# A change to a kernel

A Trainium2 kernel in Tile. Each change is traced through the code before it is run; then its result is given, and at the end why.

## The inputs

From the reference program:

~~~python
D_MODEL = 1024
BATCH = 1
SEQ = 1024
DEPTH = 2
DEC_BATCH = 1
DEC_SEQ = 64
PAST_LEN = 256
CHUNK = 64
N_MIXERS = 2
N_ATTN = (DEPTH + 1) // 2
N_HGRN = DEPTH // 2
N_HEADS = 16
N_KV = 4
HEAD_DIM = 64
GROUP = N_HEADS // N_KV
ROT_DIM = HEAD_DIM // 4
ROPE_THETA = 500000.0
WINDOW = 128
WIN_CHUNKS = WINDOW // CHUNK
Q_DIM = N_HEADS * HEAD_DIM
KV_DIM = N_KV * HEAD_DIM
HG_EXPAND = 128
HG_HEADS = D_MODEL // HG_EXPAND
HG_DK = HG_EXPAND
HG_DV = D_MODEL // HG_HEADS
HG_F = HG_HEADS * HG_DK
D_FF = 4 * D_MODEL
EPS = 1e-5
kernel_name = "hybrid_swa_sink_hgrn2_stream_step"
_drawn_inputs = setup_inputs
def setup_inputs(seed: int = 0) -> dict:
    key = jax.random.key(seed)
    ks = jax.random.split(key, 20)
    f32 = jnp.float32
    def nrm(k, shape, scale):
        return jax.random.normal(k, shape, f32) * scale
    cache_rows = min(WINDOW, PAST_LEN)
    return {
        "x_prompt": nrm(ks[0], (BATCH, SEQ, D_MODEL), 1.0),
        "x_sample": nrm(ks[1], (DEC_BATCH, DEC_SEQ, D_MODEL), 1.0),
        "cache_k": nrm(ks[2], (N_ATTN, DEC_BATCH, cache_rows, N_KV, HEAD_DIM), 1.0),
        "cache_v": nrm(ks[3], (N_ATTN, DEC_BATCH, cache_rows, N_KV, HEAD_DIM), 1.0),
        "state_s": nrm(ks[4], (N_HGRN, DEC_BATCH, HG_HEADS, HG_DK, HG_DV), 0.5),
        "mixer_norm": 1.0 + nrm(ks[5], (DEPTH, D_MODEL), 0.01),
        "mlp_norm": 1.0 + nrm(ks[6], (DEPTH, D_MODEL), 0.01),
        "attn_w_qkv": nrm(ks[7], (N_ATTN, D_MODEL, Q_DIM + 2 * KV_DIM), D_MODEL ** -0.5),
        "attn_w_o": nrm(ks[8], (N_ATTN, Q_DIM, D_MODEL), Q_DIM ** -0.5),
        "attn_sinks": nrm(ks[9], (N_ATTN, N_HEADS), 0.5),
        "hgrn_w_in": nrm(ks[10], (N_HGRN, D_MODEL, 2 * HG_F + 2 * D_MODEL), D_MODEL ** -0.5),
        "hgrn_lb": nrm(ks[11], (N_HGRN, HG_F), 1.0),
        "hgrn_out_norm": 1.0 + nrm(ks[12], (N_HGRN, HG_DV), 0.01),
        "hgrn_w_o": nrm(ks[13], (N_HGRN, D_MODEL, D_MODEL), D_MODEL ** -0.5),
        "mlp_w_up": nrm(ks[14], (DEPTH, D_MODEL, D_FF), D_MODEL ** -0.5),
        "mlp_w_down": nrm(ks[15], (DEPTH, D_FF, D_MODEL), D_FF ** -0.5),
        "final_norm": 1.0 + nrm(ks[16], (D_MODEL,), 0.01),
    }
def setup_inputs(seed=0):
    import zlib
    import numpy as np
    out = dict(_drawn_inputs(seed))
    spreads = {}
    factors = {'state_s': 7.595,
     'mixer_norm': 5.296,
     'mlp_norm': 4.599,
     'attn_sinks': 8.0,
     'hgrn_out_norm': 8.0,
     'final_norm': 5.687}
    for name, (base, spread) in spreads.items():
        noise = np.random.default_rng([zlib.crc32(name.encode()), seed]).standard_normal(out[name].shape)
        drawn = base * np.exp(spread * noise) if base else spread * noise
        out[name] = __import__('jax').numpy.asarray(drawn.astype(out[name].dtype))
    for name, factor in factors.items():
        out[name] = (out[name] * factor).astype(out[name].dtype)
    return out
~~~

## The kernel

This version passes the check below. Parts that the changes do not touch are left out, as marked.

~~~python
import math
from contextlib import ExitStack
import concourse.bass as bass
import concourse.tile as tile
from concourse import mybir
from concourse.masks import make_identity
F32 = mybir.dt.float32
F32R = mybir.dt.float32r
U8 = mybir.dt.uint8
BF16 = mybir.dt.bfloat16
AF = mybir.ActivationFunctionType
ALU = mybir.AluOpType
AX = mybir.AxisListType
PSUM = bass.MemoryType.PSUM
P = 128
D = 1024
KT = D // P
TP = 1024
TS = 64
T = TP + TS
CH64 = ((0, 384), (384, 384), (768, 320))
CH3 = ((0, 364), (364, 362), (726, 362))
CHF = ((0, 416), (416, 416), (832, 256))
CH4 = ((0, 272), (272, 272), (544, 272), (816, 272))
TH = T // 2
GROUPS = (4, 8, 6, 8, 6)
NH = 16
NKV = 4
HD = 64
NF = 32
EPS = 1e-5
NLEV = 5
NA = 6
NB = 6
class Trunk:
    def __init__(self, ctx, tc, A, O):
        self.ctx, self.tc, self.nc, self.A, self.O = ctx, tc, tc.nc, A, O
        nc = self.nc
        self.cp = ctx.enter_context(tc.tile_pool(name="const", bufs=1))
        self.wp = ctx.enter_context(tc.tile_pool(name="weights", bufs=2))
# ... lines 41 to 43 left out
        self.xp = [None] * 4
        self.xh = [cp.tile([P, T], F32R, name=f"xh{k}") for k in range(KT)]
        self.xl = [cp.tile([P, T], F32R, name=f"xl{k}") for k in range(KT)]
        self.ident = cp.tile([P, P], F32, name="ident")
        self.ones = cp.tile([P, P], F32, name="ones")
        self.eps = cp.tile([P, 1], F32, name="eps")
        self.gains = cp.tile([P, 5, KT], F32, name="gains")
        nc.sync.dma_start(self.gains[:], A["gains"])
    def new_norm(self):
        self.due = {0, 1, 2}
        self.ss = self.rstd = self.cp.tile([P, T], F32, name="ss", tag="ss")
    def pair(self, p, dt=F32):
        return self.cp.tile([P, 2, T], dt, name=f"pair{p}", tag=f"pair{p}")
    def x(self, k):
        return self.xp[k // 2][:, k % 2, :]
    def consts(self):
        nc = self.nc
        make_identity(nc, self.ident[:])
        nc.vector.memset(self.ones[:], 1.0)
        nc.vector.memset(self.eps[:], EPS)
    def weight(self, src, n=8, into=None):
        w = []
        into = into or self.wtiles()
        for a in range(0, n, 4):
            b = min(4, n - a)
            raw = self.raw()
            self.queue.dma_start(raw[:, :b, :], src[:, a:a + b, :])
            w += self.parts(raw[:, :b, :], [t[:, a:a + b, :] for t in into])
        return w
    def raw(self):
        return self.wp.tile([P, 4, P], F32, name="raw", tag="raw", bufs=3)
    def wtiles(self):
        self.half = None
        return [self.wp.tile([P, 8, P], F32R, name=f"w{t}", tag=f"w{t}", bufs=2) for t in ("hi", "lo")]
    def parts(self, raw, into=None):
        nc = self.nc
        n = raw.shape[1]
        if into is None:
            if self.half:
                ts, a, self.half = self.half, 4, None
            else:
                ts, a = self.wtiles(), 0
                self.half = ts
            into = [t[:, a:a + n, :] for t in ts]
        hi, lo = into
        nc.scalar.copy(hi, raw)
        nc.vector.tensor_sub(lo, raw, hi.bitcast(F32))
        return [(hi[:, k, :], lo[:, k, :]) for k in range(n)]
    def product(self, w, ins, c, ps=None):
        nc = self.nc
        s, n = self.CH[c]
        ps = ps or self.bank()
        last = len(ins) - 1
        for i, ((wh, wl), (ih, il)) in enumerate(zip(w, ins)):
            nc.tensor.matmul(ps[:, :n], wh, ih[:, s:s + n], start=i == 0, stop=False)
            nc.tensor.matmul(ps[:, :n], wh, il[:, s:s + n], start=False, stop=False)
            nc.tensor.matmul(ps[:, :n], wl, ih[:, s:s + n], start=False, stop=i == last)
        return ps[:, :n], s, n
    def scaled(self, c, bank=None):
        if c in self.due:
            self.due.remove(c)
            self.norm_scale(c, bank([P, 512]) if bank else self.bank())
    def banks(self, ctx, name, n):
        self.mm = ctx.enter_context(self.tc.tile_pool(name=name, bufs=n, space=PSUM))
    def bank(self):
        return self.mm.tile([P, 512], F32, name="mm", tag="mm")
    def xin(self):
        return [(self.xh[k], self.xl[k]) for k in range(KT)]
    def scale_part(self, gi, k, c):
        nc = self.nc
        s, n = self.CH[c]
        x = self.x(k)[:, s:s + n]
        g = self.gains[:, gi, k:k + 1]
        nc.scalar.activation(self.xh[k][:, s:s + n], x, AF.Copy, scale=g)
        nc.vector.scalar_tensor_tensor(self.xl[k][:, s:s + n], x, g, self.xh[k][:, s:s + n].bitcast(F32),
                                       ALU.mult, ALU.subtract)
    def square_part(self, k, c, sq=None, engine=None):
        nc = self.nc
        s, n = self.CH[c]
        x = self.x(k)[:, s:s + n]
        if k == 0:
            nc.scalar.activation(self.ss[:, s:s + n], x, AF.Square)
        else:
            sq = sq or self.small(n, k % 2)
            nc.scalar.activation(sq[:, :n], x, AF.Square)
            return (engine or nc.vector).tensor_add(self.ss[:, s:s + n], self.ss[:, s:s + n], sq[:, :n])
    def small(self, n, i):
        if n <= 8:
            return self.wp.tile([P, 8], F32, name="s", tag=f"s{i}", bufs=1)
        if n <= 384:
            return self.wp.tile([P, 384], F32, name="n", tag=f"n{i}", bufs=1)
        return self.big.tile([P, 512], F32, name="m", tag=f"m{i}", bufs=1)
    def inv_root(self, out, ps, n, dim):
        nc = self.nc
        v, y = self.small(n, 0), self.small(n, 1)
        nc.scalar.activation(out, ps, AF.Ln, bias=self.eps[:, 0:1], scale=1.0 / dim)
        nc.vector.tensor_scalar(v[:, :n], ps, 1.0 / dim, EPS, ALU.mult, ALU.add)
        nc.scalar.activation(out, out, AF.Exp, scale=-0.5)
        nc.scalar.activation(y[:, :n], out, AF.Square)
        nc.vector.tensor_mul(y[:, :n], y[:, :n], v[:, :n])
        nc.vector.tensor_scalar(y[:, :n], y[:, :n], -0.5, 1.5, ALU.mult, ALU.add)
        nc.vector.tensor_mul(out, out, y[:, :n])
    def norm_scale(self, c, ps):
        nc = self.nc
        s, n = self.CH[c]
        nc.tensor.matmul(ps[:, :n], self.ones[:], self.ss[:, s:s + n], start=True, stop=True)
        self.inv_root(self.rstd[:, s:s + n], ps[:, :n], n, D)
    def split(self, k, c):
        nc = self.nc
        s, n = self.CH[c]
        nc.scalar.copy(self.xh[k][:, s:s + n], self.x(k)[:, s:s + n])
        nc.vector.tensor_sub(self.xl[k][:, s:s + n], self.x(k)[:, s:s + n], self.xh[k][:, s:s + n].bitcast(F32))
    def attention(self):
        nc, tc, A, O = self.nc, self.tc, self.A, self.O
        with ExitStack() as ctx:
            ap = ctx.enter_context(tc.tile_pool(name="attn", bufs=1))
            self.CH = CH64
            self.banks(ctx, "mmA", 3)
            psA = ctx.enter_context(tc.tile_pool(name="psA", bufs=1, space=PSUM))
# ... lines 163 to 172 left out
            vt = ap.tile([P, 2, T], F32, name="vt", tag="qs", bufs=2)
            ps = []
            for c in range(3):
                for k in range(KT):
                    self.scale_part(0, k, c)
                for t in range(2):
                    b = psA.tile([P, 512], F32, name="v", tag=("sc", "pt")[c - 1], bufs=2) if c else None
                    ps.append(self.product(wv[t], self.xin(), c, b)[0])
            for c in range(3):
                for k in range(KT):
                    self.square_part(k, c, k and ap.tile([P, 384], F32, name="sq", tag=f"t{k % 2}", bufs=3))
# ... lines 184 to 187 left out
            sink = ap.tile([P, 8], F32, name="sink")
            nsink = ap.tile([P, 8], F32, name="nsink")
# ... lines 190 to 197 left out
            vtok = ap.tile([P, 10, 256], F32, name="vtok")
            nc.vector.memset(vtok[0:64, 9, :], 0.0)
            nc.sync.dma_start(vtok[:, 8, :], A["cache_v"])
            ptts = self.cp.tile([P, T], F32, name="ptts", tag="ss")
            ptts = [ptts[:, 384 * u:384 * u + 384].rearrange("p (n t) -> p n t", t=P) for u in range(2)]
            pbuf = [ap.tile([P, 2, 384], F32, name=f"p{i}") for i in range(2)]
            vone = [ap.tile([P, 2, 64], F32, name=f"vone{i}") for i in range(3)]
            for t in pbuf + vone:
                nc.gpsimd.memset(t[:], 0.0)
            def values(t):
                nc.sync.dma_start(O["v"][t], vt[:, t, TP - 128:T])
                for b in range(0, 9, 4):
                    pt = psA.tile([P, 4, P], F32, name="pt", tag="pt", bufs=2)
                    if b < 8:
                        for i in range(4):
                            nc.tensor.transpose(pt[:, i, :], vt[:, t, (b + i) * P:(b + i + 1) * P], self.ident[:])
                        nc.scalar.copy(vtok[:, b:b + 4, t * P:(t + 1) * P], pt[:])
                    else:
                        nc.tensor.transpose(pt[:, 0, :], vt[:, t, T - P:T], self.ident[:])
                        nc.scalar.copy(vtok[64:, 9, t * P:(t + 1) * P], pt[64:, 0, :])
            kd = [ap.tile([P, 1216], F32, name=f"kd{g}") for g in range(NKV)]
            for g in range(NKV):
                nc.sync.dma_start(kd[g][:, T:], A["cache_k"][g])
            def rope(pa, pb, place):
                wa, wb = self.weight(A["w_qkv"][pa]), self.weight(A["w_qkv"][pb])
                for c in range(3):
                    ps, s, n = self.product(wa, self.xin(), c)
                    t0 = ap.tile([P, 384], F32, name="t0", tag="t0", bufs=3)[:, :n]
                    t1 = ap.tile([P, 384], F32, name="t1", tag="t1", bufs=3)[:, :n]
# ... lines 227 to 230 left out
                    for half, (u, tab_, op) in enumerate(((t0, sr, ALU.subtract), (t1, cr, ALU.add))):
                        t2 = ap.tile([P, 384], F32, name="t2", tag="t2", bufs=2)[:, :n]
# ... lines 233 to 235 left out
                    yield
            def place_k(half, u, s, n):
                for j in range(NKV):
                    src = u[32 * j:32 * j + 32, :]
                    for r in (32 * half, 64 + 32 * half):
                        (nc.gpsimd if r < 64 else nc.sync).dma_start(kd[j][r:r + 32, s:s + n], src)
                if s + n == T:
                    nc.sync.dma_start(O["k"][half], u[:, TP - 128 - s:n])
# ... lines 244 to 246 left out
            def q_group(g, qs):
                qs.append(ap.tile([P, 17, 2, 64], F32, name="qs", tag="qs", bufs=2))
                def place_q(half, u, s, n):
                    for j in range(4):
                        src = u[32 * j:32 * j + 32, :].rearrange("p (c t) -> p c t", t=64)
                        r = 64 * (j // 2) + 32 * half
                        dst = qs[0][r:r + 32, s // 64:(s + n) // 64, j % 2, :]
                        (nc.gpsimd if g == 0 and r >= 64 else nc.sync).dma_start(dst, src)
                yield from rope(4 + 2 * g, 5 + 2 * g, place_q)
            def heads(g, qs):
                o = self.xp[g] = self.pair(g)
                def scores(m):
# ... lines 259 to 265 left out
                    nmax = ap.tile([P, 2, 2], F32, name="nmax", tag="nmax", bufs=3)
                    den = ap.tile([P, 2, 2], F32, name="den", tag="den", bufs=3)
                    es = ap.tile([P, 2, 2], F32, name="es", tag="es", bufs=3)
                    ps = [psA.tile([P, 2, 256], F32, name="sc", tag="sc", bufs=2) for u in range(2)]
# ... lines 270 to 299 left out
                def values_(m, cs, ni, nu, den, pb):
                    kts = range(0 if 0 < m < 8 else 1, 3)
                    for u in range(2):
                        pt = psA.tile([P, 4, P], F32, name="pt", tag="pt", bufs=2)
# ... lines 304 to 306 left out
                    po = psA.tile([P, 2, 2, 128], F32, name="po", tag="po")
                    dv = slice(g * 64, g * 64 + 64)
                    for u in range(2):
                        def term(kt, out, v, start, stop):
                            nc.tensor.matmul(out, ptts[u][:, kt, :], v, start=start, stop=stop)
# ... lines 312 to 321 left out
                    ob = ap.tile([P, 4, 64], F32, name="ob", tag="ob")
# ... lines 323 to 325 left out
                    pq = psA.tile([P, 4, 128], F32, name="pq", tag="po")
# ... lines 327 to 339 left out
            def drain(g):
                for _ in g:
                    pass
            def mixed(main, fill, num):
                acc = 0.0
                for _ in main:
                    acc += num
                    while acc >= 1.0:
                        acc -= 1.0
                        next(fill, None)
                drain(fill)
# ... lines 351 to 357 left out
            self.queue = nc.sync
    def mix_out(self, wa, res, na):
        nc = self.nc
        def take(p):
            for k in (2 * p, 2 * p + 1):
                for c in range(3):
                    self.split(k, c)
            self.xp[p] = self.pair(p)
            nc.sync.dma_start(self.xp[p][:], res[:, 2 * p:2 * p + 2, :])
# ... lines 367 to 374 left out
        take(3)
    def mix_acc(self, w, ins, d, c):
        ps, s, n = self.product(w, ins, c)
        self.nc.vector.tensor_add(self.x(d)[:, s:s + n], self.x(d)[:, s:s + n], ps)
    def mix_rest(self, wa, wb, op, na):
        self.new_norm()
        ins = self.xin()
        def squares(k):
            for c in range(len(self.CH)):
                self.square_part(k, c)
        self.CH = CH64
        for d in range(6):
            if d >= na:
                w = self.weight(wa[d])
            elif d % 4 == 0:
                w = self.weight(wb[:, 2 * d:min(2 * na, 2 * d + 8), :], min(8, 2 * (na - d)))
            for c in range(3):
                if d < na:
                    self.mix_acc(w[2 * (d % 4):2 * (d % 4) + 2], ins[6:], d, c)
                else:
                    self.mix_acc(w, ins, d, c)
            squares(d)
            if d % 2:
                op.b11(d // 2)
                op.t24(d // 2)
        ws = [self.weight(wa[d]) for d in (6, 7)]
        self.CH = CH4
        for c in range(4):
            for d in (6, 7):
                self.mix_acc(ws[d - 6], ins, d, c)
        for j in range(2):
            for d in (6, 7):
                for c in (2 * j, 2 * j + 1):
                    self.square_part(d, c)
            if j == 0:
                for p in range(3):
                    op.b12(p)
                op.b11(3)
                op.b12(3)
        for p in range(3):
            op.t3(p)
    def recurrence(self):
        nc, tc, A, O = self.nc, self.tc, self.A, self.O
        with ExitStack() as ctx:
            hp = ctx.enter_context(tc.tile_pool(name="hgrn", bufs=1))
            self.CH = CH64
            self.banks(ctx, "mmB", 3)
            pb = ctx.enter_context(tc.tile_pool(name="psB", bufs=4, space=PSUM))
            def bank(shape):
                return pb.tile(shape, F32, name="pb", tag="pb")
            lb = hp.tile([P, 8], F32, name="lb")
            om = hp.tile([P, 8], F32, name="om")
            on = hp.tile([P, 1], F32, name="on")
            masks = hp.tile([P, 512], U8, name="masks")
            reset = hp.tile([P, T], BF16, name="reset")
            mf = hp.tile([P, 512], F32, name="mf", tag="tmp", bufs=2)
# ... lines 431 to 444 left out
            sct = [hp.tile([P, 9, P], F32, name=f"sct{i}") for i in range(1)]
            for t in sct:
                nc.gpsimd.memset(t[:], 0.0)
            for p in range(4):
                nc.sync.dma_start(self.xd[:, 2 * p:2 * p + 2, :], self.xp[p][:])
                self.xp[p] = None
            def sig(out, z, sign):
                nc.scalar.activation(out, z, AF.Exp, scale=-sign)
                nc.scalar.activation(out, out, AF.Ln, bias=1.0)
                nc.scalar.activation(out, out, AF.Exp, scale=-1.0)
            def proj(piece):
                w = self.weight(A["w_in"][piece])
                z = hp.tile([P, T], F32, name="z", tag="z", bufs=3)
# ... lines 458 to 467 left out
            def tmp():
                return hp.tile([P, T], F32, name="tmp", tag="tmp", bufs=2)
            def gates(h):
                r = {}
                z = proj(8 + h)
                r["f"] = f = hp.tile([P, T], F32, name="f", tag="f")
                bk = self.pair(3) if h % 2 else hp.tile([P, 2, T], F32, name="bk", tag="bk")
# ... lines 475 to 484 left out
                r["q"] = q = hp.tile([P, 9, 192], F32, name="q", tag="q", bufs=2)
# ... lines 486 to 494 left out
                r["v"] = v = hp.tile([P, 9, P], F32, name="v", tag="v", bufs=2)
                for b0 in range(0, 9, 4):
                    pt = pb.tile([P, 4, P], F32, name="pv", tag="pv", bufs=1)
# ... lines 498 to 505 left out
            def gate(h):
                z = proj(24 + h)
                t = tmp()
                sig(t[:], z[:], 1.0)
                nc.vector.scalar_tensor_tensor(z[:], z[:], on[:, 0:1], t[:], ALU.mult, ALU.mult)
                return z
            def mix(h, r):
# ... lines 513 to 567 left out
                eb = hp.tile([P, 17], F32, name="eb", tag="eb", bufs=2)
# ... lines 569 to 590 left out
                kt = hp.tile([P, 9, P], F32, name="kt", tag="kt", bufs=1)
# ... lines 592 to 600 left out
                st = hp.tile([P, 11, P], F32, name="st", tag="st", bufs=1)
# ... lines 602 to 618 left out
            def tail(h, sc, v, q, st, g):
                p = h // 2
                if h % 2 == 0:
                    self.xp[p] = self.pair(p) if h < 6 else hp.tile([P, 2, T], F32, name="o", tag="bk")
                ov = self.x(h)
                for b0 in range(0, 9, 3):
                    po = bank([P, 3, P])
                    q2 = hp.tile([P, 3], F32, name="hss", tag="hss", bufs=2)
# ... lines 627 to 629 left out
                    for i in range(3):
# ... lines 631 to 637 left out
                        sq = self.wp.tile([P, 384], F32, name="hsq", tag="n1", bufs=1)[:, :P]
                        nc.scalar.activation(sq[r_, :], po[r_, i, :], AF.Square, accum_out=q2[r_, i:i + 1])
                    rs = hp.tile([P, 3], F32, name="hrs", tag="hrs", bufs=2)
                    self.inv_root(rs[:], q2[:], 3, P)
                    on_ = self.wp.tile([P, 384], F32, name="hon", tag="n0", bufs=1).rearrange("p (n t) -> p n t", t=P)
# ... lines 643 to 658 left out
    def operands(self, gi, ep, up):
        nc = self.nc
        eh, el = ([ep.tile([P, T], F32R, name=f"e{t}{i}", tag=f"e{t}{i}") for i in range(6)] for t in "hl")
        B = {}
        for p in range(4):
            B["b11", p] = eh[p], el[p], 0
            B["t2", p] = eh[p], el[p], 1
            B["t4", p] = eh[4 + p // 2], el[4 + p // 2], p % 2
            B["t3", p] = self.xh[p], self.xl[p], 0
            B["b21", p] = self.xh[p], self.xl[p], 1
            B["t1", p] = B["b12", p] = self.xh[4 + p], self.xl[4 + p], 0
            B["b22", p] = self.xh[4 + p], self.xl[4 + p], 1
        B = {k: (h[:, TH * i:TH * i + TH], l[:, TH * i:TH * i + TH]) for k, (h, l, i) in B.items()}
        d1 = [None] * 4
        def tt():
            return up.tile([P, TH], F32, name="tt", tag="tt", bufs=3)[:]
        def quarter(p, i, j):
            return self.xp[p][:, i, TH * j:TH * j + TH], self.gains[:, gi, 2 * p + i:2 * p + i + 1]
        def scaled(dst, x, g):
            hi, lo = dst
            nc.scalar.activation(hi, x, AF.Copy, scale=g)
            nc.vector.scalar_tensor_tensor(lo, x, g, hi.bitcast(F32), ALU.mult, ALU.subtract)
        def split(dst, x):
            hi, lo = dst
            nc.scalar.copy(hi, x)
            nc.vector.tensor_sub(lo, x, hi.bitcast(F32))
        class Ops:
            def __getitem__(_, k):
                return B[k]
            def b11(_, p):
                scaled(B["b11", p], *quarter(p, 0, 0))
            def b12(_, p):
                scaled(B["b12", p], *quarter(p, 0, 1))
            def odd(_, p):
                scaled(B["b21", p], *quarter(p, 1, 0))
                scaled(B["b22", p], *quarter(p, 1, 1))
            def t1(_, p):
                scaled(B["t1", p], d1[p], quarter(p, 0, 0)[1])
            def t24(_, p):
                (x21, gb), (x22, _b), ga = quarter(p, 1, 0), quarter(p, 1, 1), quarter(p, 0, 0)[1]
                d1[p] = up.tile([P, TH], F32, name="d1", tag="d1", bufs=4)[:]
                nc.vector.tensor_sub(d1[p], quarter(p, 0, 1)[0], quarter(p, 0, 0)[0])
                g22, t2, t4 = tt(), tt(), tt()
                nc.scalar.activation(g22, x22, AF.Copy, scale=gb)
                nc.vector.scalar_tensor_tensor(t2, d1[p], ga, g22, ALU.mult, ALU.subtract)
                split(B["t2", p], t2)
                nc.vector.scalar_tensor_tensor(t4, x21, gb, t2, ALU.mult, ALU.add)
                split(B["t4", p], t4)
            def t3(_, p):
                (x12, ga), (x22, gb) = quarter(p, 0, 1), quarter(p, 1, 1)
                g22, t3 = tt(), tt()
                nc.scalar.activation(g22, x22, AF.Copy, scale=gb)
                nc.vector.scalar_tensor_tensor(t3, x12, ga, g22, ALU.mult, ALU.subtract)
                split(B["t3", p], t3)
        return Ops()
    def up(self, ctx, layer, op, up):
        nc = self.nc
        pu = ctx.enter_context(self.tc.tile_pool(name=f"pu{layer}", bufs=4, space=PSUM))
        def acc():
            return pu.tile([P, 2, 512], F32, name="pu", tag="pu")[:, :, :TH // 2]
        def cols(t):
            return t.rearrange("p (c n) -> p c n", c=2)
        turn, work = {}, []
        def room(name):
            i = turn[name] = turn.get(name, -1) + 1
            if name == "y":
                return work[i // 4 % 2][:, i % 4, :]
            j = 2 * ("s1", "s2", "s3", "c").index(name) + i % 2
            return work[2 + j // 4][:, j % 4, :]
        def norm(j, ps):
            out = self.rstd[:, TH * j:TH * j + TH]
            for c in range(2):
                nc.tensor.matmul(ps[:, c, :], self.ones[:], cols(out)[:, c, :], start=True, stop=True)
            v, y = (up.tile([P, TH], F32, name="tt", tag="tt", bufs=3)[:] for i in range(2))
            nc.vector.tensor_scalar(cols(v), ps, 1.0 / D, EPS, ALU.mult, ALU.add)
            nc.scalar.activation(out, v, AF.Ln)
            nc.scalar.activation(out, out, AF.Exp, scale=-0.5)
            nc.scalar.activation(y, out, AF.Square)
            nc.vector.tensor_mul(y, y, v)
            nc.vector.tensor_scalar(y, y, -0.5, 1.5, ALU.mult, ALU.add)
            nc.vector.tensor_mul(out, out, y)
        def whole(t, ps, i):
            w = self.parts(raw(t, i, self.wp))
            for p in range(4):
                for j in range(2):
                    for c in range(2):
                        for n, (x, y) in enumerate(((0, 0), (0, 1), (1, 0))):
                            nc.tensor.matmul(ps[j][:, c, :], w[p][x], cols(op[f"b{i + 1}{j + 1}", p][y])[:, c, :],
                                             start=i == p == n == 0, stop=i == 1 and p == 3 and n == 2)
        def raw(t, i, pool):
            r = self.raw() if pool is self.wp else pool.tile([P, 4, P], F32, name="raw", tag="raw", bufs=2)
            nc.sync.dma_start(r[:], self.A["w_up"][layer, t, i])
            return r[:]
        def mul(ps, w, name, more=False):
            for p in range(4):
                (wh, wl), (ih, il) = w[p], op[name, p]
                for c in range(2):
                    for i, (a, b) in enumerate(((wh, ih), (wh, il), (wl, ih))):
                        nc.tensor.matmul(ps[:, c, :], a, cols(b)[:, c, :], start=not more and p == i == 0,
                                         stop=p == 3 and i == 2, skip_group_check=True)
        def finish(t, j, a):
            y = room("y")
            r = self.rstd[:, TH * j:TH * j + TH]
            nc.vector.scalar_tensor_tensor(cols(y), a, 0.0, cols(r), ALU.max, ALU.mult)
            nc.scalar.activation(y, y, AF.Square)
            nc.gpsimd.dma_start(self.yk[layer][t, :, TH * j:TH * j + TH], y)
        def plus(name, ps, b):
            t = cols(room(name))
            nc.vector.tensor_tensor(t, ps, b, ALU.add)
            return t
        pn = [acc(), acc()]
        ps = [acc(), acc()]
        whole(0, ps, 0)
        self.half = None
# ... lines 773 to 777 left out
        ps = [ps, [acc(), acc()]]
# ... lines 779 to 784 left out
        for p in range(4):
            nc.sync.dma_start(self.xk[layer][:, 2 * p:2 * p + 2, :], self.xp[p][:])
        work += [self.pair(p).rearrange("p a (b n) -> p (a b) n", b=2) for p in range(4)]
        self.xp = [None] * 4
        for t in range(2):
            for j in range(2):
                finish(t, j, ps[t][j])
        def diff(tag, n, f, a, b):
            if tag == "q":
                t = up.tile([P, 4, P], F32, name=tag, tag=tag, bufs=n)[:]
            else:
                t = up.tile([P, TH], F32, name=tag, tag=tag, bufs=n)[:, :4 * P].rearrange("p (k n) -> p k n", k=4)
            f(t, a, b)
            return t
        add, sub = nc.vector.tensor_add, nc.vector.tensor_sub
        for m in range(1, NF // 2):
            ta, tb = 2 * m, 2 * m + 1
            a11 = raw(ta, 0, self.wp)
            b1, b2, b3, b4 = (acc() for i in range(4))
# ... lines 804 to 812 left out
            mul(b3, self.parts(q3), "t3")
            s3 = plus("s3", b3, s2)
            mul(b4, self.parts(q1), "t1")
            finish(tb, 1, plus("c", b4, s3))
            a12 = raw(ta, 1, up)
            mul(b1, self.parts(a12), "b21", True)
            finish(ta, 0, b1)
            mul(b3, self.parts(a22), "t4", True)
            finish(tb, 0, plus("c", b3, s2))
            q4 = diff("tt", 3, add, a12, q2)
            mul(b4, self.parts(q4), "b22", True)
            finish(ta, 1, plus("c", b4, s2))
    def down(self, ctx, layer, final, ep):
        nc, tc, A = self.nc, self.tc, self.A
        self.banks(ctx, f"pd{layer}", 8)
        hp = ctx.enter_context(tc.tile_pool(name=f"down{layer}", bufs=1))
        self.CH = CH3
        def hidden(t, hh, hl):
            y = hl[:].bitcast(F32)
            nc.gpsimd.dma_start(y, self.yk[layer][t])
            nc.scalar.copy(hh[:], y)
            nc.vector.tensor_sub(hl[:], y, hh[:].bitcast(F32))
            return hh, hl
        def normed(c, ks):
            s, n = self.CH[c]
            for k in ks:
                y = hp.tile([P, 416], F32, name="y", tag="y", bufs=4)
                nc.vector.scalar_tensor_tensor(y[:, :n], self.x(k)[:, s:s + n], self.gains[:, 4, k:k + 1],
                                               self.rstd[:, s:s + n], ALU.mult, ALU.mult)
                nc.sync.dma_start(self.O["y"][:, k, s:s + n], y[:, :n])
        k0 = 0
        for g, n in enumerate(GROUPS):
            last = g == len(GROUPS) - 1
            hs = []
            for i in range(n):
                if g % 2:
                    h = self.xh[i], self.xl[i]
                else:
                    h = (ep.tile([P, T], F32R, name=f"e{t}{i}", tag=f"e{t}{i}") for t in "hl")
                hs.append(hidden(k0 + i, *h))
            if not g:
                self.xp = [self.pair(p) for p in range(4)]
                for p in range(4):
                    nc.sync.dma_start(self.xp[p][:], self.xk[layer][:, 2 * p:2 * p + 2, :])
            if last:
                self.new_norm()
            def part(d, into=None):
                return self.weight(A["w_down"][layer, d, :, k0:k0 + n, :], n, into)
            if last and final:
                self.CH, self.big = CHF, hp
                order = (6, 7, 0, 1, 2, 3, 4, 5)
                ws = {d: part(d, [t[i][:, :n * P].rearrange("p (n t) -> p n t", t=P) for t in (self.xh, self.xl)])
                      for d, i in zip(range(KT), order)}
                for c in range(3):
                    for d in range(KT):
                        self.mix_acc(ws[d], hs, d, c)
                        done = self.square_part(d, c)
                        if c and d == 2:
                            self.scaled(c - 1)
                            normed(c - 1, (range(KT), range(3))[c - 1])
                self.scaled(2)
                with tc.issue_after(done.ins):
                    normed(1, range(3, KT))
                    normed(2, range(KT))
                return
            for d in range(KT):
                w = part(d)
                for c in range(3):
                    self.mix_acc(w, hs, d, c)
                if last:
                    for c in range(3):
                        self.scale_part(2, d, c)
                        if d:
                            self.square_part(d - 1, c)
            k0 += n
        for c in range(3):
            self.square_part(KT - 1, c)
    def mlp(self, layer, wa, wb, na, final):
        tc = self.tc
        with ExitStack() as ctx:
            ep = ctx.enter_context(tc.tile_pool(name=f"mlp{layer}", bufs=1))
            with ExitStack() as c2:
                up = c2.enter_context(tc.tile_pool(name=f"up{layer}", bufs=1))
                with ExitStack() as c3:
                    self.banks(c3, f"mr{layer}", 8)
                    op = self.operands(1 + 2 * layer, ep, up)
                    self.mix_rest(wa, wb, op, na)
                with ExitStack() as c3:
                    self.up(c3, layer, op, up)
            with ExitStack() as c2:
                self.down(c2, layer, final, ep)
    def run(self):
        A = self.A
        self.attention()
        self.mlp(0, A["w_oa"], A["w_ob"], NA, False)
        self.recurrence()
        self.mlp(1, A["hw_oa"], A["hw_ob"], NB, True)
_PERM = list(range(0, 8)) + list(range(16, 40)) + list(range(8, 16)) + list(range(40, 64))
def _masks():
    import numpy as np
    m = np.zeros((P, 512), np.float32)
    s = np.arange(P)
    for lev in range(NLEV + 1):
        h = 32 >> lev
        for c in range(64):
            seg = c // h
            m[:, lev * 64 + c] = (s // (2 * h) == seg) & (s % (2 * h) < h)
    m[:, 384:] = np.eye(P)
    return m
def _rope():
    import numpy as np
    pos = np.concatenate([np.arange(TP), 256 + np.arange(TS)]).astype(np.float32)
    inv = (500000.0 ** (-(np.arange(8, dtype=np.float64) * 2.0) / 16.0)).astype(np.float32)
    ang = (pos[:, None] * inv[None, :]).astype(np.float32).astype(np.float64)
    c = np.ones((32, T), np.float32)
    s = np.zeros((32, T), np.float32)
    c[:8] = np.cos(ang).T
    s[:8] = np.sin(ang).T
    return np.stack([np.tile(c, (4, 1)), np.tile(s, (4, 1))], axis=1)
def _pieces(w, cols):
    import numpy as np
    w = w[:, cols]
    k, n = w.shape
    return np.ascontiguousarray(w.reshape(k // P, P, n // P, P).transpose(2, 1, 0, 3))
def _wo(w, na):
    import numpy as np
    p = w.reshape(KT, P, KT, P).transpose(2, 1, 0, 3)
    b = p[:na, :, 6:, :].transpose(1, 0, 2, 3).reshape(P, 2 * na, P)
    return np.ascontiguousarray(p), np.ascontiguousarray(b)
def layout(i):
# ... lines 943 to 947 left out
    for part in (0, 1):
        cols += [1024 + 64 * j + d for j in range(NKV) for d in _PERM[32 * part:32 * part + 32]]
    for g in range(NKV):
        for part in (0, 1):
# ... lines 952 to 958 left out
    a["hw_oa"], a["hw_ob"] = _wo(i["hgrn_w_o"][0], NB)
    a["w_in"] = _pieces(i["hgrn_w_in"][0], slice(None))
    a["w_up"] = i["mlp_w_up"].reshape(2, 4, 2, P, NF, P).transpose(0, 4, 2, 3, 1, 5)
    a["w_down"] = i["mlp_w_down"].reshape(2, NF, P, KT, P).transpose(0, 3, 2, 1, 4)
    a["gains"] = np.stack([i["mixer_norm"][0], i["mlp_norm"][0], i["mixer_norm"][1], i["mlp_norm"][1],
                           i["final_norm"]]).reshape(5, KT, P).transpose(2, 0, 1)
    a["sinks"] = np.repeat(i["attn_sinks"][0].reshape(8, 2).T, 64, axis=0)
    ck = i["cache_k"][0, 0][:, :, _PERM].transpose(1, 2, 0)
# ... lines 967 to 975 left out
OUTS = {"y": (P, KT, T), "k": (2, P, 192), "v": (2, P, 192), "s": (8, P, 2, P), "tail": (2, 64, 256)}
def restore(r):
# ... lines 978 to 987 left out
    return (c(y[None, :TP]), c(y[None, TP:]), c(k[None, None, :128]), c(v[None, None, :128]), c(s[0][None, None]),
            c(ks[None, None]), c(vs[None, None]), c(s[1][None, None]))
def build(tc, A, O, xd, xk, yk):
    nc = tc.nc
    with ExitStack() as ctx:
        t = Trunk(ctx, tc, A, O)
        t.xd, t.xk, t.yk = xd, xk, yk
        t.nc.gpsimd.dma_start(O["tail"], A["tail"])
        t.run()
def kernel(**inputs):
# ... lines 998 to 1002 left out
    A = {k: nc.dram_tensor("in_" + k, a.shape, mybir.dt.from_np(a.dtype), kind="ExternalInput").ap()
         for k, a in arrays.items()}
    O = {k: nc.dram_tensor("out_" + k, s, F32, kind="ExternalOutput").ap() for k, s in OUTS.items()}
    xd = nc.dram_tensor("x_keep", (P, KT, T), F32, kind="Internal").ap()
    xk = [nc.dram_tensor(f"x_mlp{l}", (P, KT, T), F32, kind="Internal").ap() for l in range(2)]
    yk = [nc.dram_tensor(f"y_mlp{l}", (NF, P, T), F32, kind="Internal").ap() for l in range(2)]
    with tile.TileContext(nc, schedule_with_timeline_sim=True) as tc:
        build(tc, A, O, xd, xk, yk)
    r = run_bass_kernel_spmd(nc, [{"in_" + k: a for k, a in arrays.items()}], core_ids=[0])
    return restore({k: r.results[0]["out_" + k] for k in OUTS})
~~~

## The check

Each version is built for the chip and then run in the instruction-level simulator with its race detector on. The run must end, and the outputs must be finite and agree with the reference within bounds. A version can fail by a data race, a semaphore race, a deadlock, NaN or inf, wrong values, a read of memory that it has not written, or a refusal by the build. The simulator fills memory that was never written with NaN and refuses most reads of bytes that still belong to an earlier tile. Tile gives a tile its slot at its first write; tiles of one tag take their slots in the order in which the code first writes them, while other ready work may be reordered; a deadlock over slots is found when the kernel is built. The race detector takes semaphore waits and drains, with what follows from them, as order. Queue order serves between TensorE's matmuls and transposes, except in the row-tile case below; on another engine it does not order a compute instruction's write after an earlier compute instruction's read, whatever the distance. It also counts as data races, when nothing orders them, two engines on one PSUM bank and 32-partition quadrant, reads included; two matmuls from different row tiles of one tiling mode into one bank and quadrant; and two Pool instructions in which different Q7 cores both read or both write the same 16 partitions, the cores being counted from each operand's start partition. A wait on an engine's compute instruction covers its earlier compute instructions. Most reads of SBUF or PSUM bytes last written under another tensor's name are refused, padding included.

## Change 1, to the kernel above

~~~diff
--- before.py
+++ after.py
@@ -23,7 +23,15 @@
 CHF = ((0, 416), (416, 416), (832, 256))
 CH4 = ((0, 272), (272, 272), (544, 272), (816, 272))
 TH = T // 2
-GROUPS = (4, 8, 6, 8, 6)
+PRODS = (
+    (((1, 0), "+", (1, 1)), "b11", ((1, 0, "+"), (1, 1, "-")), ("e0", "e2", "x0", "x2")),
+    (((1, 1),), "b21-b11", ((1, 0, "+"), (0, 0, "+")), ("e4", "x4", "x6", "x0")),
+    (((0, 1), "-", (1, 1)), "b21+b22", ((0, 0, "+"),), ("e0", "e2", "x2", "x4")),
+    (((0, 0), "+", (0, 1)), "b22", ((0, 0, "-"), (0, 1, "+")), ("e4", "x0", "x6", "x2")),
+    (((0, 0), "+", (1, 1)), "b11+b22", ((0, 0, "+"), (1, 1, "+")), ("e0", "e2", "x4", "e4")),
+    (((0, 0),), "b12-b22", ((0, 1, "+"), (1, 1, "+")), ("x0", "x2", "x6", "x4")),
+    (((1, 0), "-", (0, 0)), "b11+b12", ((1, 1, "+"),), ("e0", "e2", "e4", "x0")),
+)
 NH = 16
 NKV = 4
 HD = 64
@@ -658,7 +666,8 @@
                 pass
     def operands(self, gi, ep, up):
         nc = self.nc
-        eh, el = ([ep.tile([P, T], F32R, name=f"e{t}{i}", tag=f"e{t}{i}") for i in range(6)] for t in "hl")
+        eh, el = self.eh, self.el = [[ep.tile([P, T], F32R, name=f"e{t}{i}", tag=f"e{t}{i}") for i in range(6)]
+                                     for t in "hl"]
         B = {}
         for p in range(4):
             B["b11", p] = eh[p], el[p], 0
@@ -711,11 +720,11 @@
                 nc.vector.scalar_tensor_tensor(t3, x12, ga, g22, ALU.mult, ALU.subtract)
                 split(B["t3", p], t3)
         return Ops()
-    def up(self, ctx, layer, op, up):
-        nc = self.nc
-        pu = ctx.enter_context(self.tc.tile_pool(name=f"pu{layer}", bufs=4, space=PSUM))
-        def acc():
-            return pu.tile([P, 2, 512], F32, name="pu", tag="pu")[:, :, :TH // 2]
+    def keep(self, layer, name, p, t):
+        i = [n for _, n, _, _ in PRODS].index(name)
+        self.nc.gpsimd.dma_start(self.yk[layer][i, p // 2, :, p % 2, :], t)
+    def up(self, layer, op, up, acc):
+        nc = self.nc
         def cols(t):
             return t.rearrange("p (c n) -> p c n", c=2)
         turn, work = {}, []
@@ -761,7 +770,11 @@
             r = self.rstd[:, TH * j:TH * j + TH]
             nc.vector.scalar_tensor_tensor(cols(y), a, 0.0, cols(r), ALU.max, ALU.mult)
             nc.scalar.activation(y, y, AF.Square)
-            nc.gpsimd.dma_start(self.yk[layer][t, :, TH * j:TH * j + TH], y)
+            return y
+        def mixed(p, f, na, a, sign, nb, b):
+            t = up.tile([P, TH], F32, name="d1", tag="d1", bufs=4)[:]
+            f(t, a, b)
+            self.keep(layer, na + sign + nb, p, t)
         def plus(name, ps, b):
             t = cols(room(name))
             nc.vector.tensor_tensor(t, ps, b, ALU.add)
@@ -769,7 +782,6 @@
         pn = [acc(), acc()]
         ps = [acc(), acc()]
         whole(0, ps, 0)
-        self.half = None
         for p in range(4):
             op.odd(p)
         for j in range(2):
@@ -786,9 +798,15 @@
             nc.sync.dma_start(self.xk[layer][:, 2 * p:2 * p + 2, :], self.xp[p][:])
         work += [self.pair(p).rearrange("p a (b n) -> p (a b) n", b=2) for p in range(4)]
         self.xp = [None] * 4
-        for t in range(2):
-            for j in range(2):
-                finish(t, j, ps[t][j])
+        (y11, y12), (y21, y22) = ([finish(t, j, ps[t][j]) for j in range(2)] for t in range(2))
+        add, sub = nc.vector.tensor_add, nc.vector.tensor_sub
+        self.keep(layer, "b11", 0, y11)
+        self.keep(layer, "b22", 0, y22)
+        mixed(0, add, "b11", y11, "+", "b22", y22)
+        mixed(0, sub, "b21", y21, "-", "b11", y11)
+        mixed(0, add, "b21", y21, "+", "b22", y22)
+        mixed(0, sub, "b12", y12, "-", "b22", y22)
+        mixed(0, add, "b11", y11, "+", "b12", y12)
         def diff(tag, n, f, a, b):
             if tag == "q":
                 t = up.tile([P, 4, P], F32, name=tag, tag=tag, bufs=n)[:]
@@ -796,7 +814,6 @@
                 t = up.tile([P, TH], F32, name=tag, tag=tag, bufs=n)[:, :4 * P].rearrange("p (k n) -> p k n", k=4)
             f(t, a, b)
             return t
-        add, sub = nc.vector.tensor_add, nc.vector.tensor_sub
         for m in range(1, NF // 2):
             ta, tb = 2 * m, 2 * m + 1
             a11 = raw(ta, 0, self.wp)
@@ -813,80 +830,146 @@
             mul(b3, self.parts(q3), "t3")
             s3 = plus("s3", b3, s2)
             mul(b4, self.parts(q1), "t1")
-            finish(tb, 1, plus("c", b4, s3))
+            y22 = finish(tb, 1, plus("c", b4, s3))
+            self.keep(layer, "b22", m, y22)
             a12 = raw(ta, 1, up)
             mul(b1, self.parts(a12), "b21", True)
-            finish(ta, 0, b1)
+            y11 = finish(ta, 0, b1)
+            self.keep(layer, "b11", m, y11)
+            mixed(m, add, "b11", y11, "+", "b22", y22)
             mul(b3, self.parts(a22), "t4", True)
-            finish(tb, 0, plus("c", b3, s2))
+            y21 = finish(tb, 0, plus("c", b3, s2))
+            mixed(m, sub, "b21", y21, "-", "b11", y11)
+            mixed(m, add, "b21", y21, "+", "b22", y22)
             q4 = diff("tt", 3, add, a12, q2)
             mul(b4, self.parts(q4), "b22", True)
-            finish(ta, 1, plus("c", b4, s2))
-    def down(self, ctx, layer, final, ep):
+            y12 = finish(ta, 1, plus("c", b4, s2))
+            mixed(m, sub, "b12", y12, "-", "b22", y22)
+            mixed(m, add, "b11", y11, "+", "b12", y12)
+    def down(self, layer, final, hp, acc):
         nc, tc, A = self.nc, self.tc, self.A
-        self.banks(ctx, f"pd{layer}", 8)
-        hp = ctx.enter_context(tc.tile_pool(name=f"down{layer}", bufs=1))
-        self.CH = CH3
-        def hidden(t, hh, hl):
-            y = hl[:].bitcast(F32)
-            nc.gpsimd.dma_start(y, self.yk[layer][t])
-            nc.scalar.copy(hh[:], y)
-            nc.vector.tensor_sub(hl[:], y, hh[:].bitcast(F32))
-            return hh, hl
+        self.CH = CH4
+        def pair_of(slot):
+            i = int(slot[1])
+            return [(self.eh, self.el) if slot[0] == "e" else (self.xh, self.xl)][0], (i, i + 1)
+        def load(j, i):
+            (hs, ls), n = pair_of(PRODS[j][3][i])
+            for q, k in enumerate(n):
+                y = ls[k][:].bitcast(F32)
+                nc.gpsimd.dma_start(y, self.yk[layer][j, 2 * i + q].rearrange("p a n -> p (a n)"))
+                nc.scalar.copy(hs[k][:], y)
+                nc.vector.tensor_sub(ls[k][:], y, hs[k][:].bitcast(F32))
+        def raw(m, block, i, own):
+            r = self.raw() if own else hp.tile([P, 4, P], F32, name="raw", tag="raw", bufs=3)
+            nc.sync.dma_start(r[:], A["w_down"][layer, 2 * m + block[0], :, block[1], 4 * i:4 * i + 4, :])
+            return r[:]
+        def weights(a, m, i):
+            r = raw(m, a[0], i, True)
+            if len(a) > 1:
+                q = hp.tile([P, 4, P], F32, name="q", tag="q", bufs=2)[:]
+                nc.vector.tensor_tensor(q, r, raw(m, a[2], i, False), ALU.add if a[1] == "+" else ALU.subtract)
+                r = q
+            return self.parts(r)
+        def mul(ps, w, j, i, cs, first, last):
+            (hs, ls), n = pair_of(PRODS[j][3][i])
+            for k in range(4):
+                t, o = n[k // 2], TH * (k % 2)
+                for c in cs:
+                    s = slice(o + TH // 2 * c, o + TH // 2 * c + TH // 2)
+                    for x, (a, b) in enumerate(((0, hs), (0, ls), (1, hs))):
+                        done = nc.tensor.matmul(ps[:, c, :], w[k][a], b[t][:, s], start=first and k == x == 0,
+                                                stop=last and k == 3 and x == 2)
+            return done
+        def evacuate(ps, m, outs, cs=(0, 1)):
+            n = TH // 2
+            for r, h, f in outs:
+                for t, u in [(self.xp[m][:, r, TH * h:TH * h + TH].rearrange("p (c n) -> p c n", c=2), ps)] \
+                        if len(cs) == 2 else [(self.xp[m][:, r, TH * h + n * c:TH * h + n * c + n], ps[:, c, :]) for c in cs]:
+                    nc.vector.tensor_tensor(t, t, u, ALU.add if f == "+" else ALU.subtract)
+        def scale(k, cs):
+            if not final:
+                for c in cs:
+                    self.scale_part(2, k, c)
+        def square(k, cs):
+            for c in cs:
+                done = self.square_part(k, c)
+            return done
         def normed(c, ks):
             s, n = self.CH[c]
             for k in ks:
-                y = hp.tile([P, 416], F32, name="y", tag="y", bufs=4)
+                y = hp.tile([P, 272], F32, name="y", tag="y", bufs=6)
                 nc.vector.scalar_tensor_tensor(y[:, :n], self.x(k)[:, s:s + n], self.gains[:, 4, k:k + 1],
                                                self.rstd[:, s:s + n], ALU.mult, ALU.mult)
                 nc.sync.dma_start(self.O["y"][:, k, s:s + n], y[:, :n])
-        k0 = 0
-        for g, n in enumerate(GROUPS):
-            last = g == len(GROUPS) - 1
-            hs = []
-            for i in range(n):
-                if g % 2:
-                    h = self.xh[i], self.xl[i]
-                else:
-                    h = (ep.tile([P, T], F32R, name=f"e{t}{i}", tag=f"e{t}{i}") for t in "hl")
-                hs.append(hidden(k0 + i, *h))
-            if not g:
-                self.xp = [self.pair(p) for p in range(4)]
-                for p in range(4):
-                    nc.sync.dma_start(self.xp[p][:], self.xk[layer][:, 2 * p:2 * p + 2, :])
-            if last:
+        def norm(c):
+            self.norm_scale(c, acc()[:, 0, :])
+        H0, H1 = (0, 1), (2, 3)
+        self.xp = [None] * 4
+        for i in range(4):
+            load(0, i)
+        done = None
+        for j, (a, name, outs, slots) in enumerate(PRODS):
+            end = j == len(PRODS) - 1
+            for m in range(4):
+                order = list(range(4))
+                if m == 3:
+                    i = 3 if end else slots.index(PRODS[j + 1][3][3])
+                    order = [i] + [k for k in order if k != i]
+                ps = acc()
+                if end and final and m == 3:
+                    w = {i: weights(a, m, i) for i in order}
+                    for c in range(2):
+                        for i in order:
+                            mul(ps, w[i], j, i, (c,), i == order[0], i == order[-1])
+                        evacuate(ps, m, outs, (c,))
+                        done = square(7, (2 + c,))
+                        if c == 0:
+                            norm(2)
+                            normed(2, range(3))
+                    norm(3)
+                    with tc.issue_after(done.ins):
+                        normed(2, range(3, KT))
+                        normed(3, range(KT))
+                    return
+                for i in order:
+                    last = mul(ps, weights(a, m, i), j, i, (0, 1), i == order[0], i == order[-1])
+                    if end and m == 3 and i == order[0]:
+                        for k in (0, 1):
+                            scale(k, H0)
+                        scale(0, H1)
+                        scale(1, H1)
+                if j == 0:
+                    self.xp[m] = self.pair(m)
+                    if done:
+                        with tc.issue_after(done.ins):
+                            nc.sync.dma_start(self.xp[m][:], self.xk[layer][:, 2 * m:2 * m + 2, :])
+                    else:
+                        nc.sync.dma_start(self.xp[m][:], self.xk[layer][:, 2 * m:2 * m + 2, :])
+                done = last
+                evacuate(ps, m, outs)
+                if not end and m < 3:
+                    load(j + 1, m)
+                if j == 5:
+                    square(2 * m, H1)
+                if end:
+                    square(2 * m + 1, H1)
+                    if m in (1, 2):
+                        scale(2 * m + 1, H1)
+                    if final and m < 2:
+                        norm(m)
+                        normed(m, range(KT))
+            if not end:
+                load(j + 1, 3)
+            if j == 4:
                 self.new_norm()
-            def part(d, into=None):
-                return self.weight(A["w_down"][layer, d, :, k0:k0 + n, :], n, into)
-            if last and final:
-                self.CH, self.big = CHF, hp
-                order = (6, 7, 0, 1, 2, 3, 4, 5)
-                ws = {d: part(d, [t[i][:, :n * P].rearrange("p (n t) -> p n t", t=P) for t in (self.xh, self.xl)])
-                      for d, i in zip(range(KT), order)}
-                for c in range(3):
-                    for d in range(KT):
-                        self.mix_acc(ws[d], hs, d, c)
-                        done = self.square_part(d, c)
-                        if c and d == 2:
-                            self.scaled(c - 1)
-                            normed(c - 1, (range(KT), range(3))[c - 1])
-                self.scaled(2)
-                with tc.issue_after(done.ins):
-                    normed(1, range(3, KT))
-                    normed(2, range(KT))
-                return
-            for d in range(KT):
-                w = part(d)
-                for c in range(3):
-                    self.mix_acc(w, hs, d, c)
-                if last:
-                    for c in range(3):
-                        self.scale_part(2, d, c)
-                        if d:
-                            self.square_part(d - 1, c)
-            k0 += n
-        for c in range(3):
-            self.square_part(KT - 1, c)
+                for k in range(KT):
+                    square(k, H0)
+            if j == 5:
+                for k in range(2, KT):
+                    scale(k, H0)
+                for k in (2, 4, 6):
+                    scale(k, H1)
+        scale(7, H1)
     def mlp(self, layer, wa, wb, na, final):
         tc = self.tc
         with ExitStack() as ctx:
@@ -897,10 +980,13 @@
                     self.banks(c3, f"mr{layer}", 8)
                     op = self.operands(1 + 2 * layer, ep, up)
                     self.mix_rest(wa, wb, op, na)
-                with ExitStack() as c3:
-                    self.up(c3, layer, op, up)
+                pu = ctx.enter_context(tc.tile_pool(name=f"pu{layer}", bufs=4, space=PSUM))
+                def acc():
+                    return pu.tile([P, 2, 512], F32, name="pu", tag="pu")[:, :, :TH // 2]
+                self.up(layer, op, up, acc)
             with ExitStack() as c2:
-                self.down(c2, layer, final, ep)
+                hp = c2.enter_context(tc.tile_pool(name=f"down{layer}", bufs=1))
+                self.down(layer, final, hp, acc)
     def run(self):
         A = self.A
         self.attention()
@@ -959,7 +1045,7 @@
     a["hw_oa"], a["hw_ob"] = _wo(i["hgrn_w_o"][0], NB)
     a["w_in"] = _pieces(i["hgrn_w_in"][0], slice(None))
     a["w_up"] = i["mlp_w_up"].reshape(2, 4, 2, P, NF, P).transpose(0, 4, 2, 3, 1, 5)
-    a["w_down"] = i["mlp_w_down"].reshape(2, NF, P, KT, P).transpose(0, 3, 2, 1, 4)
+    a["w_down"] = i["mlp_w_down"].reshape(2, NF // 2, 2, P, KT, P).transpose(0, 4, 3, 2, 1, 5)
     a["gains"] = np.stack([i["mixer_norm"][0], i["mlp_norm"][0], i["mixer_norm"][1], i["mlp_norm"][1],
                            i["final_norm"]]).reshape(5, KT, P).transpose(2, 0, 1)
     a["sinks"] = np.repeat(i["attn_sinks"][0].reshape(8, 2).T, 64, axis=0)
@@ -1005,7 +1091,7 @@
     O = {k: nc.dram_tensor("out_" + k, s, F32, kind="ExternalOutput").ap() for k, s in OUTS.items()}
     xd = nc.dram_tensor("x_keep", (P, KT, T), F32, kind="Internal").ap()
     xk = [nc.dram_tensor(f"x_mlp{l}", (P, KT, T), F32, kind="Internal").ap() for l in range(2)]
-    yk = [nc.dram_tensor(f"y_mlp{l}", (NF, P, T), F32, kind="Internal").ap() for l in range(2)]
+    yk = [nc.dram_tensor(f"y_mlp{l}", (7, NF // 4, P, 2, TH), F32, kind="Internal").ap() for l in range(2)]
     with tile.TileContext(nc, schedule_with_timeline_sim=True) as tc:
         build(tc, A, O, xd, xk, yk)
     r = run_bass_kernel_spmd(nc, [{"in_" + k: a for k, a in arrays.items()}], core_ids=[0])
~~~

### Trace

**Step 1, the diff in order.**
- `GROUPS` becomes `PRODS`: seven products, each with weight blocks, a hidden name, output signs and four operand slots.
- `operands` keeps the e tiles as `self.eh, self.el`.
- `keep` is new and writes `yk[layer][i, p // 2, :, p % 2, :]`. `up` takes `acc` from outside.
- `finish` returns `y`; `mixed` takes tag `d1` (bufs 4) and stores sums.
- `self.half = None` after `whole(0, ps, 0)` goes. The m loop gains `keep` and `mixed` calls.
- `down` is rewritten: CH4 chunks, tags `raw` (3), `q` (2), `y` (6), accumulators from `acc()`, in-place `xp` updates.
- `mlp` opens `pu` for both halves. The `w_down` layout and `yk` shape change.

**Step 2, the algebra.** Do the signs rebuild C = A·B? Block (r, s) is output tile `2 * m + r` and hidden parity s. Products in code order are (A21+A22)B11, A22(B21-B11), (A12-A22)(B21+B22), (A11+A12)B22, (A11+A22)(B11+B22), A11(B12-B22), (A21-A11)(B11+B12).
- C11 takes +1, +2, -3, +4 (counted from 0).
- C21 takes +0, +1. C12 takes +3, +5.
- C22 takes -0, +4, +5, +6.

These are Strassen's sums. In `up`, `finish(ta, 0)` is y11, `finish(ta, 1)` y12, `finish(tb, 0)` y21 and `finish(tb, 1)` y22. All seven `keep` names occur in PRODS, for p = 0 and for m = 1 to 15.

**Step 3, layouts.** `w_down` reshapes to (2, 16, 2, 128, 8, 128) and is transposed to (layer, d, p, parity, m, n). `[layer, 2m+block[0], :, block[1], 4i:4i+4, :]` is therefore [128, 4, 128], matching `r`. `yk` is (7, 8, 128, 2, 544). `load(j, i)` reads entries 2i and 2i+1, flattened to 1088 columns. In `mul`, k = 3 takes `n[1]` and offset 544, which is p = 4i+3: entry 2i+1, part 1. The indices agree.

**Step 4, operand slots.** Does `load(j + 1, m)`, emitted for m < 3, overwrite an operand that product j still needs?
- j=0 uses e0 e2 x0 x2; the first three loads go to e4 x4 x6.
- j=1 uses e4 x4 x6 x0; loads go to e0 e2 x2.
- j=2 uses e0 e2 x2 x4; loads go to e4 x0 x6.
- j=3 uses e4 x0 x6 x2; loads go to e0 e2 x4.
- j=4 uses e0 e2 x4 e4; loads go to x0 x2 x6.
- j=5 uses x0 x2 x6 x4; loads go to e0 e2 e4.

The fourth load reuses a live slot, but `load(j + 1, 3)` is emitted after the m loop. `order` only puts that slot's matmuls first at m = 3, and every `slots.index` lookup finds its slot. The reads come first in the code, so Tile orders each write after them.

**Step 5, y lifetimes and `d1`.** `room("y")` turns through eight places. One m takes four, and y22 is last read after the fourth `finish` of the same m, so nothing is overwritten early. `d1` also held operand differences, last read by `op.t1`. That call is on left-out lines, but `quarter` indexes `self.xp[p]`, so it must precede `self.xp = [None] * 4`, which precedes `mixed(0, ...)`. The four slots are then free to turn over behind their DMAs.

**Step 6, PSUM.** `pu` has 4 × 2 banks = 8, opened after `mr` closes. `ps[:, c, :]` holds 272 columns of one bank. `start` fires once per bank, at `order[0]`, k = x = 0, so the two open groups sit in different banks. `norm_scale` receives `acc()[:, 0, :]`, 272 wide with n = 272. `evacuate` has one PSUM input and writes SBUF, which is legal on VectorE. The second product into an `acc` slot waits on the release of the first.

**Step 7, final values before norm and scale.** After j=4 no product touches half 0, so `square(k, H0)` for all k is right, with k=0 initialising `ss`. At j=5 row 0 half 1 is finished per m, hence `square(2 * m, H1)`, with k=0 first again. At the end the odd k follow. Layer 0 must scale every part: k=2..7 H0 and 2, 4, 6 H1 after j=5; 3 and 5 H1 at m=1, 2; 0 and 1 after the x0 matmuls of m=3; `scale(7, H1)` last. That is complete. The last product uses x0, meaning `xh[0]` and `xh[1]`, and these are written only after `i == order[0]` (i = 3). Slots x2 to x6 are idle by then.

**Step 8, the lost `self.half = None`.** Does the parity of `parts` change? `self.weight` leaves `half` None, `whole` runs four times, and the m loop runs 15 × 7. Two of those seven would be on left-out lines, inferred from seven Winograd products. That is 109, odd. `down` adds 27 × 4 = 108 before the final m = 3, so `half` is set there. The four weights then fill the second half of X, both halves of Y and the first half of Z, while `w{t}` has two buffers.

Z therefore waits for X. X's last readers are the c=1 matmuls of `w[order[0]]`, which the code places after the c=0 matmuls that need Z. Is this a cycle? Those c=1 matmuls write `ps[:, 1, :]`, another bank, with their own `start`. They read X and operands already loaded, and depend on nothing from c=0. First writes of one tag keep code order; other ready work may be reordered. The c=1 matmuls of `order[0]` can run while c=0 waits, and X is then released. No data edge closes the cycle, though the build depends here on the scheduler moving PE work ahead.

**Step 9, other slots.** For the four `q` tiles (bufs 2), each is freed by its own copy and subtract, and q0 and q1 need only X and Y. The two `raw` tags are freed by the `tensor_tensor`. `n0`/`n1` serve 272 ≤ 384 columns, so `self.big` is not needed. `pair(m)` in `down` waits for the work tiles of `up`, whose readers all precede.

**Step 10, `issue_after`.** At j=0 `done` is a matmul and the traced instruction is a sync DMA. The edge applies on `done`'s own engine, so it adds nothing here. In the final block `done` is the vector add for k=7, and `normed` comes later in the code, so no cycle arises.

**Step 11, space and memory.** The `down` pool is 6144 + 4096 + 6528 = 16768 bytes. `up` held at least tt 6528, d1 8704 and raw 4096 = 19328 and is closed first, so the peak does not rise. `pu` outlives `up`, but it is in PSUM. `xk` and all `yk` entries are written before they are read, and `xp[m]` is loaded before `evacuate`. `y = ls[k][:].bitcast(F32)` is filled by DMA before its reads.

**Step 12, weighing.** No definite fault was found. Most exposed is Z's slot in the final m = 3, closed by `ps[:, c, :]` putting c=1 in its own bank, free to run first; a build deadlock is the leading alternative. Riskiest new data access is `load(j + 1, 3)` into a live slot, closed by its place after the m loop. The forecast is a pass.

Verdict before the run: it passes the check (chance of passing: 70 in 100).

### Result

The version deadlocked.

~~~text
DeadlockException: Deadlock detected!
Tile whi_26824 (needed by I-26826, InstTensorCopy from kernel.py::97) is waiting for a slot of tag 'whi' (without tag= or offset=, a tile's tag is its name) of pool 'weights' (bufs=2); all of that tag's slots are held by whi_26756, whi_26806.
If the tiles on a line above must be live at the same time, raise bufs= for their tag or give some of them another tag.
  line 1095, in kernel: with tile.TileContext(nc, schedule_with_timeline_sim=True) as tc:
~~~

## Trying a fix

Step 8 named this: whi_26756 is X (its second half holds `order[0]`), whi_26806 is Y, whi_26824 is Z. The escape by early c=1 matmuls did not happen. The final four weights must start on a fresh tile; resetting there depends on no earlier count of `parts`.

~~~diff
--- before.py
+++ after.py
@@ -918,4 +918,5 @@
                 ps = acc()
                 if end and final and m == 3:
+                    self.half = None
                     w = {i: weights(a, m, i) for i in order}
                     for c in range(2):
~~~

The four weights now fill exactly two `whi` and two `wlo` tiles, which fits bufs=2. The slots they take belong to tiles read last by the m=2 matmuls, none of which waits for m=3. The abandoned half of X is never read. No space is added. The remaining risk is a second fault in the new `down`, hidden because the build stopped first; its indices, slots and banks recount cleanly. Chance of passing: 84 in 100.

The patched version passed the check.

The run confirms that starting a fresh pair before the final four weights ends the deadlock; the patched version was not run on a chip. The patch cures the fault and gives up one unused half of a pair. "must start on a fresh tile" is too strong, since the message also offers raising `bufs=`; restoring the reset after `whole(0, ps, 0)` is another place for the reset, though its even count rests on left-out lines. The odd count of Step 8 rests on the same lines, and the message bears it out: from an even count the four weights would fill only two pairs. The run does not show why the c=1 matmuls stayed behind.

## Why change 1 failed

The deciding rule, from the code and the message, is that the first write of a tile waits for a slot of its tag, and a slot is released only after every reader of the tile in it. Here three pairs are live together in code order against two buffers. The absence of a data edge guarantees no early release. Before the change, the final weights went into `self.xh` and `self.xl` through `into` and took no `whi` slot, so a pending half could not matter there.

On a chip. The build stops while the instructions are being ordered, so no program exists and nothing reaches a chip.

The trace in hindsight. Step 8 went wrong at its close. It reached the pending half and the three pairs, then dismissed the deadlock with "The c=1 matmuls of `order[0]` can run while c=0 waits". That takes the absence of a data edge as proof that they are free to run early. Separate banks show only that no data passes between the two groups; they do not show that the later group will be issued early.

Step 9's "q0 and q1 need only X and Y" is true, but its "each is freed by its own copy and subtract" brings no release for the fourth `q`, whose copy goes into Z and is the copy named in the message. Step 12 repeats the error of Step 8 where it calls Z's slot closed by the separate bank, though it did keep a build deadlock as the leading alternative. The patched version passed, so no second fault showed.

To carry over. When a change removes a reset of a pairing state such as `self.half`, carry the call parity to each block that holds several weight tiles at once, and count the tiles live in code order against `bufs`. Do not rely on the scheduler moving a later reader ahead to free a slot.
